# Two-layer conditioned network: gated FFNs, pooling, two attentions, state-space scan

A Trainium2 kernel in raw Bass, and a series of changes to it. Each change is traced through the code, then its result is given.

Weights arrive as a stream of units: the sync queue loads each into one of four landing slots, the Scalar engine (ACT) writes its high part, the Vector engine its low part, and the Tensor engine (PE) multiplies the parts. Results collect in the PSUM buffers `acc4`, `tiles`, `nrm` and `mods`, which ACT and the Vector engine read out; the counts `freed["a"]` and `freed["d"]` follow the reads of `tiles`. The FFNs run as unrolled ends around `Fori` loops, while the attentions, the state-space steps and the gates are fully unrolled, with later weight units split ahead by `ahead()`. Pool prepares tables, constants and some rotary products. All order between engines, and much of the order within one, comes from semaphores whose counts follow unit, tile, head-pair and part numbers.

## The inputs

The reference program's inputs, by name, type and shape:

~~~text
x: float32 [1, 256, 1024]
c: float32 [1, 1024]
ada_w: float32 [2, 1024, 9216]
ada_b: float32 [2, 9216]
norm_g: float32 [2, 3, 1024]
ffn_w_in: float32 [2, 2, 1024, 5632]
ffn_w_out: float32 [2, 2, 2816, 1024]
pool_w: float32 [1, 4, 256, 256]
pool_scale: float32 [1, 1024]
kv_norm: float32 [1024]
kv_ada_w: float32 [1024, 2048]
kv_ada_b: float32 [2048]
w_kv: float32 [1024, 2048]
k_norm: float32 [128]
w_q: float32 [1, 1024, 1024]
q_norm: float32 [1, 128]
w_o: float32 [1, 1024, 1024]
c_2: float32 [1, 1024]
positions_2: int32 [1, 256]
w_ada_2: float32 [1, 1024, 3072]
b_ada_2: float32 [1, 3072]
g_pre_2: float32 [1, 1024]
w_in_2: float32 [1, 1024, 5664]
ssm_log_dt_2: float32 [1, 64]
ssm_a_re_2: float32 [1, 64, 64]
ssm_a_im_2: float32 [1, 64, 64]
ssm_b_re_2: float32 [1, 64, 64, 16]
ssm_b_im_2: float32 [1, 64, 64, 16]
ssm_c_re_2: float32 [1, 64, 16, 64]
ssm_c_im_2: float32 [1, 64, 16, 64]
ssm_d_2: float32 [1, 1024]
w_glu_2: float32 [1, 1024, 2048]
b_glu_2: float32 [1, 2048]
g_q_norm_2: float32 [1, 256]
w_q_up_2: float32 [1, 256, 1536]
g_kv_norm_2: float32 [1, 256]
w_kv_up_2: float32 [1, 256, 2048]
w_br_ssm_2: float32 [1, 1024, 1024]
w_br_mla_2: float32 [1, 1024, 1024]
w_out_2: float32 [1, 1024, 1024]
g_post_2: float32 [1, 1024]
~~~

## The kernel

This version passes the check below. Parts that the changes do not touch are left out, as marked.

~~~python
from contextlib import ExitStack
import numpy as np
import concourse.bass as bass
from concourse import mybir
F32 = mybir.dt.float32
F32R = mybir.dt.float32r
I32 = mybir.dt.int32
ALU = mybir.AluOpType
ACT = mybir.ActivationFunctionType
AX = mybir.AxisListType.X
P = 128
D = 1024
KT = D // P
T = 256
FFN_TILES = 22
WIDTH = 1024
EPS = 1e-6
HEADS_1, HEAD_DIM = 8, 128
HEADS_2, QK_2, V_2 = 16, 96, 64
TWO_PI = 6.283185307179586
PHASES = [("ffn0", 66), ("pool", 2), ("ffn1", 66), ("kv", 16), ("ffn2", 66), ("q", 8), ("o", 8), ("ffn3", 66),
          ("lat", 4), ("kr", 1), ("u", 8), ("qup", 4), ("kvup", 4), ("zm", 8), ("glm", 8), ("brm", 8),
          ("zs", 8), ("gls", 8), ("glu", 16), ("brs", 8), ("out", 8)]
UNIT, N_UNITS = {}, 0
# ... lines 25 to 27 left out
FFN_BASE = [UNIT[f"ffn{f}"] for f in range(4)]
RING, LAND = 4, 4
GW = 512
N_G = 46
G_PRE, G_POOL = 4, 1
G_FIRST = [1, 1, 1, 0]
SEGMENTS = [[(5, "silu")], [(5, "silu")], [(5, "silu")], [(1, "silu"), (3, "c2"), (1, None)]]
G_FFN = [4, 16, 27, 38]
M_LAYER = [0, 88]
M_KV, M_2 = 72, 160
N_MOD = 184
TILES = [("ffn0", 22, "d"), ("pool", 8, "d"), ("ffn1", 22, "d"), ("k", 8, "a"), ("ffn2", 22, "d"),
# ... lines 40 to 42 left out
TILE, OWNER = {}, []
# ... lines 44 to 46 left out
TILE_UNITS = {"pool": ("pool", 0, 4), "k": ("kv", 0, 1), "qup": ("qup", 0, 2), "kvup": ("kvup", 0, 3),
# ... lines 48 to 64 left out
def freed_count(o):
    return OWNER[o], OWNER[:o + 1].count(OWNER[o])
VEC, NV = {}, 0
# ... lines 68 to 72 left out
CON, NC_ = {}, 0
# ... lines 74 to 77 left out
POOL_W = (2, 4, 8, 16)
PAD = 16
CH = 32
NCH = T // CH
GATES = [(_name, _n) for _name in ("glm", "brm", "zs", "gls") for _n in range(KT)]
def zm_tile(n):
    return TILE["att2+zm"] + 2 * n + 1
def att2_tile(g):
    return TILE["att2+zm"] + 2 * g
def g_unit(base, j):
    return base + (2 * j if j < 2 else 3 * j - 1)
def o_unit(base, j):
    return base + (65 if j == FFN_TILES - 1 else 3 * j + 4)
def build_program(nc, stream, gstream, vecs_d, cons_d, mask2_d, xin, pos_d, ssm_b, ssm_c, out):
    with ExitStack() as ctx:
        def sb(name, shape, dt=F32):
            return ctx.enter_context(nc.sbuf_tensor(name, shape, dt))
        def sem(name):
            return ctx.enter_context(nc.semaphore(name))
# ... lines 97 to 170 left out
        acc4 = ctx.enter_context(nc.psum_tensor("acc4", [P, 4, 512], F32))
        tiles = ctx.enter_context(nc.psum_tensor("tiles", [P, 2, 512], F32))
        nrm = ctx.enter_context(nc.psum_tensor("nrm", [P, 512], F32))
        mods = ctx.enter_context(nc.psum_tensor("mods", [P, 512], F32))
# ... lines 175 to 187 left out
        b_in, c_in, mask_in, out_st = sem("b_in"), sem("c_in"), sem("mask_in"), sem("out_st")
        freed = {"d": sem("freed_d"), "a": sem("freed_a")}
        part_done = sem("part_done")
        x_upd = sem("x_upd")
        sq_done, nrm_done, rt_done = sem("sq_done"), sem("nrm_done"), sem("rt_done")
        t_done, xh_done, xl_done = sem("t_done"), sem("xh_done"), sem("xl_done")
        silu_done, hh_done, h_done = sem("silu_done"), sem("hh_done"), sem("h_done")
        dve_s, act_s, pool_s = sem("dve_s"), sem("act_s"), sem("pool_s")
        csilu_done, ang_done, sin_done = sem("csilu_done"), sem("ang_done"), sem("sin_done")
        hcos_done = sem("hcos_done")
        hread_done, v_done = sem("hread_done"), sem("v_done")
        hsq_done, hs_done, hrt_done = sem("hsq_done"), sem("hs_done"), sem("hrt_done")
        kn_done, hrot_done, rope_done = sem("kn_done"), sem("hrot_done"), sem("rope_done")
        s_done, sm_done, mx_done, ex_done = sem("s_done"), sem("sm_done"), sem("mx_done"), sem("ex_done")
        pn_done, pt_done, pe_done = sem("pn_done"), sem("pt_done"), sem("pe_done")
        af_done, ah_done, al_done = sem("af_done"), sem("ah_done"), sem("al_done")
        lsq_done, lsum_done, lrt_done = sem("lsq_done"), sem("lsum_done"), sem("lrt_done")
        krot_done, kr_done, kb_done = sem("krot_done"), sem("kr_done"), sem("kb_done")
        qrot_done, qrope_done = sem("qrot_done"), sem("qrope_done")
# ... lines 207 to 217 left out
        def wait_freed(eng, o):
            who, n = freed_count(o)
            eng.wait_ge(freed[who], n)
        def vec(name, a=0, n=1):
            return vecs[:, VEC[name] + a:VEC[name] + a + n]
        def con(name, n):
            return cons[:, CON[name]:CON[name] + n]
        ident, ones = con("ident", P), con("ones", P)
        cos1, sin1 = con("cos1", T), con("sin1", T)
        STAGE = [(M_LAYER[0], 8 + M_LAYER[0], ("norm_g", 0)), (24, 32, ("norm_g", 8)), (48, 56, ("norm_g", 16)),
                 (M_KV, M_KV + 8, ("kv_norm", 0)), (88, 96, ("norm_g", 24)), (112, 120, ("norm_g", 32)),
                 (136, 144, ("norm_g", 40)), (M_2, M_2 + 8, ("g_pre", 0))]
        SPLITS = {0: 1, 1: 2, 2: 3, 3: 4, 4: 5, 5: 6, 6: 7, 7: 8}
        def wait_bank(eng, o):
            if o >= 2:
                who, n = freed_count(o - 2)
                eng.wait_ge(freed[who], n)
        def load_unit(sp, u, slot, i=0):
            if u >= LAND:
                sp.wait_ge(lo_done, i * 12 + (u - LAND + 1))
            sp.dma_start(land[:, slot], stream[i * 12 + u]).then_inc(landed[slot], 16)
        def split_hi(act, u, i=0):
            act.wait_ge(landed[u % LAND], i * (16 * 12 // LAND) + 16 * (u // LAND + 1))
# ... lines 241 to 243 left out
        def split_lo(dve, u, i=0):
            dve.wait_ge(hi_done, i * 12 + (u + 1))
            nc.vector.tensor_tensor(w_lo[:, u % RING], land[:, u % LAND], w_hi[:, u % RING].bitcast(F32),
                                    ALU.subtract).then_inc(lo_done, 1)
        def products(pe, outs, pairs, start=True, stop=True, **kw):
            last = None
            for n, (lh, ll, rh, rl) in enumerate(pairs):
# ... lines 251 to 255 left out
        def w_tile(u, a, n):
            return w_hi[:, u % RING, a:a + n], w_lo[:, u % RING, a:a + n]
        block = ctx.enter_context(nc.Block())
        @block.sync
        def _(sp):
            def g_load(b, i=0):
                if b >= 2:
                    sp.wait_ge(g_done, i * 2 + (b - 1))
                sp.dma_start(g_land[:, b % 2], gstream[i * 2 + b]).then_inc(g_landed[b % 2], 16)
            def units(name, n):
                for u in range(UNIT[name], UNIT[name] + n):
                    load_unit(sp, u, u % LAND)
            n_first = CON["ones"] + P
            sp.dma_start(vecs[:], vecs_d).then_inc(vec_in, 16)
            g_load(0)
            sp.dma_start(cons[:, 0:n_first], cons_d[:, 0:n_first]).then_inc(one_in, 16)
            g_load(1)
            sp.dma_start(x[:], xin).then_inc(x_in, 16)
            g_load(2)
            g_load(3)
            sp.dma_start(cons[:, n_first:], cons_d[:, n_first:]).then_inc(con_in, 16)
            for k in range(LAND):
                load_unit(sp, k, k)
            sp.dma_start(pos_i[64:96].bitcast(I32), pos_d).then_inc(pos_in, 16)
            for f in range(4):
                base, b = FFN_BASE[f], G_FFN[f]
# ... lines 282 to 299 left out
                    g_load(G_PRE + 11)
                    units("pool", 2)
                elif f == 1:
                    units("kv", 16)
                elif f == 2:
                    units("q", 8)
                    units("o", 8)
            wait_freed(sp, TILE["att1"] + 3)
            sp.dma_start(con("mask", 2 * T), mask2_d).then_inc(mask_in, 16)
            for name, n in PHASES[8:13]:
                units(name, n)
            sp.wait_ge(al_done, 4)
            sp.wait_ge(kb_done, 1)
            sp.dma_start(c_raw, ssm_c).then_inc(c_in, 16)
            units("zm", 8)
            units("glm", 6)
            wait_tile(sp, att2_tile(7))
            sp.dma_start(b_sb, ssm_b).then_inc(b_in, 16)
            for u in range(UNIT["glm"] + 6, N_UNITS):
                load_unit(sp, u, u % LAND)
            for k in range(KT):
                sp.wait_ge(fin_done, k + 1)
                sp.dma_start(out[:, k], x[:, k]).then_inc(out_st, 16)
            sp.wait_ge(out_st, 16 * KT)
        @block.tensor
        def _(pe):
            def reduce_block(b, i=0):
                pe.wait_ge(g_done, i * 2 + (b + 1))
                for q in range(4):
                    m = nc.tensor.matmul(mods[:, bass.ds(i * 8 + (4 * b + q), 1)],
                                         g_acc[:, b % 2, q * P:(q + 1) * P], ones[:, 0:1], start=True, stop=True)
                m.then_inc(g_red, 1)
            def sum_squares(n):
                if n:
                    pe.wait_ge(rt_done, n)
                for k in range(KT):
                    pe.wait_ge(sq_done, KT * n + k + 1)
                    m = nc.tensor.matmul(nrm[:, 0:T], ones, t_buf[:, k], start=(k == 0), stop=(k == KT - 1))
                m.then_inc(nrm_done, 1)
            def column_unit(u, o, hi, lo, split_sem=None, before=0, n_out=P):
                wait_bank(pe, o)
                pe.wait_ge(lo_done, u + 1)
                for k in range(KT):
                    if split_sem is not None:
                        pe.wait_ge(split_sem, before + k + 1)
                    m = products(pe, tiles[0:n_out, o % 2, 0:T],
                                 [(*w_tile(u, k * n_out, n_out), hi[:, k], lo[:, k])], start=(k == 0), stop=(k == KT - 1))
                m.then_inc(used, 1)
# ... lines 348 to 370 left out
            def ffn(f, stage):
                base, o0, b = FFN_BASE[f], TILE[f"ffn{f}"], G_FFN[f]
                nd = OWNER[:o0].count("d")
                for j in range(2):
                    wait_bank(pe, o0 + j)
                    gate_unit(base, j, g_unit(base, j), 0, SPLITS[stage] if j == 0 else None)
                    up_unit(j, g_unit(base, j) + 1, 0)
                if f == 2:
                    pe.wait_ge(v_done, 2)
                out_unit(f, 0, o_unit(base, 0), 0, 0)
                if G_FIRST[f]:
                    reduce_block(b)
                    b += 1
                j0 = 2
                for reps, vector in SEGMENTS[f]:
                    with pe.Fori(0, reps) as i:
                        for m in range(4):
                            j = j0 + m
                            u = g_unit(base, j)
                            pe.wait_ge(freed["d"], i * 4 + (nd + j - 1))
                            gate_unit(base, j, u, i)
                            up_unit(j, u + 1, i)
                            out_unit(f, j - 1, u + 2, i, 4)
                            if vector and m % 2 == 1:
                                reduce_block(b + m // 2, i)
                    j0 += 4 * reps
                    b += 2 * reps if vector else 0
                out_unit(f, FFN_TILES - 1, o_unit(base, FFN_TILES - 1), 0, 0)
            def head_sum(n):
# ... lines 400 to 403 left out
                pe.wait_ge(hsq_done, n + 1)
                nc.tensor.matmul(nrm[:], ones, rope_sq, start=True, stop=True).then_inc(hs_done, 1)
            def head_rot(n):
                pe.wait_ge(hrt_done, min(n + 2, 4 * (n // 4) + 4))
                if n % 4 == 3:
                    pe.wait_ge(hread_done, n)
                pe.wait_ge(kn_done, n + 1)
                nc.tensor.matmul(nrm[:], con("rot1", P), rope_kn, start=True, stop=True).then_inc(hrot_done, 1)
            def head_steps(n0, h):
                if h in (5, 7, 9, 11):
                    head_rot(n0 + (h - 5) // 2)
                if h in (2, 4, 6, 8):
                    head_sum(n0 + h // 2 - 1)
# ... lines 417 to 457 left out
                        beside(g)
            pe.wait_ge(one_in, 16)
            reduce_block(0)
            reduce_block(1)
            sum_squares(0)
            for b in range(2, G_PRE):
                reduce_block(b)
            ffn(0, 0)
            sum_squares(1)
            for q in range(2):
                u = UNIT["pool"] + q
                pe.wait_ge(lo_done, u + 1)
                for g in range(2):
                    for n in range(2):
                        o = TILE["pool"] + 4 * q + 2 * g + n
                        k0 = 4 * q + 2 * g
                        wait_bank(pe, o)
                        pe.wait_ge(xl_done, KT * (SPLITS[1] - 1) + k0 + 2)
                        m = products(pe, tiles[:, o % 2, 0:T],
                                     [(*w_tile(u, (2 * g + k) * 256 + n * P, P), x_hi[:, k0 + k], x_lo[:, k0 + k])
                                      for k in range(2)])
                        m.then_inc(used if (g, n) == (1, 1) else part_done, 1)
            reduce_block(G_PRE + 11)
            sum_squares(2)
            ffn(1, 2)
            sum_squares(3)
            for h in range(HEADS_1):
                column_unit(UNIT["kv"] + h, TILE["k"] + h, x_hi, x_lo, xl_done if h == 0 else None,
                            KT * (SPLITS[3] - 1))
                head_steps(0, h)
            for k in range(KT):
                u = UNIT["kv"] + 8 + k
# ... lines 490 to 504 left out
            head_steps(4, 11)
            attention(0, 4, lambda g: TILE["att1"] + g, qT, kT, v1, P, P, ws1, lambda g: pe.wait_ge(rope_done, 4 + g + 1))
            for n in range(KT):
                if n == 0:
# ... lines 509 to 525 left out
            wait_freed(pe, TILE["kr"])
            nc.tensor.matmul(acc4[0:QK_2, 2, 0:T], rot2, kr_buf[0:QK_2, 0], start=True, stop=True).then_inc(krot_done, 1)
            for n in range(2, KT):
                column_unit(UNIT["u"] + n, TILE["u"] + n, x_hi, x_lo)
            for n in range(4):
                u = UNIT["qup"] + n
                pe.wait_ge(lo_done, u + 1)
                if n == 0:
                    pe.wait_ge(al_done, 4)
                for pair in range(2):
                    o = TILE["qup"] + 2 * n + pair
# ... lines 537 to 542 left out
            for n in range(4):
# ... lines 544 to 556 left out
                    m = products(pe, tiles[:, o % 2, tt * T:(tt + 1) * T],
                                 [(a_hi[:, 2 + k, tt * P:(tt + 1) * P], a_lo[:, 2 + k, tt * P:(tt + 1) * P],
                                   *(w[:, u % RING, k * 512:(k + 1) * 512].rearrange("p (h c) -> p h c", c=P)[:, :, V_2:P]
                                     for w in (w_hi, w_lo))) for k in range(2)])
                m.then_inc(used, 1)
                for g in (2 * n, 2 * n + 1):
                    wait_freed(pe, TILE["qup"] + g)
                    if g >= 2:
                        pe.wait_ge(qrope_done, g - 1)
                    nc.tensor.matmul(acc4[0:QK_2, 2 + g % 2], rot2, q2[0:QK_2, 2 * g:2 * g + 2], start=True,
                                     stop=True).then_inc(qrot_done, 1)
            attention(4, 8, att2_tile, q2, k2, v2, QK_2, V_2, ws2, lambda g: (
                pe.wait_ge(qrope_done, g + 1), pe.wait_ge(kb_done, 1), wait_freed(pe, TILE["kvup"] + 11)),
                lambda g: column_unit(UNIT["zm"] + g, zm_tile(g), x_hi, x_lo))
            def ssm_b_step(s):
                if s == 0:
                    pe.wait_ge(b_in, 16)
                if s >= 2:
                    pe.wait_ge(bu_free, s - 1)
                f, jj = s // 2, 2 * (s % 2)
                for j in range(2):
                    r = 32 * (jj + j)
# ... lines 579 to 615 left out
        def _(act):
            chain = [0]
            def link(ins):
                chain[0] += 1
                ins.then_inc(act_s, 1)
                act.wait_ge(act_s, chain[0])
# ... lines 622 to 624 left out
            def squares(n, ready):
                nc.scalar.activation(eps_root, con("eps", 1), ACT.Sqrt)
                for k in range(KT):
                    ready(k)
                    nc.scalar.square(t_buf[:, k], x[:, k]).then_inc(sq_done, 1)
                act.wait_ge(nrm_done, n + 1)
                nc.scalar.activation(rx, nrm[:, 0:T], ACT.Sqrt, bias=con("eps", 1), scale=1.0 / D).then_inc(rt_done, 1)
            def norm_hi(stage):
                n = SPLITS[stage] - 1
                for k in range(KT):
                    act.wait_ge(t_done, KT * n + k + 1)
                    nc.scalar.activation(x_hi[:, k], t_buf[:, k], ACT.Identity,
                                         bias=coef[:, stage, 8 + k:9 + k]).then_inc(xh_done, 1)
            def silu_step(f, j, u, i, per):
                act.wait_ge(used, i * 12 + (u + 1))
                if j >= 2 or per:
                    nd = OWNER[:TILE[f"ffn{f}"]].count("d")
                    if nd + j - 1 > 0:
                        act.wait_ge(freed["d"], i * per + (nd + j - 1))
                nc.scalar.activation(silu_b[:, j % 2], tiles[:, j % 2, 0:T], ACT.Silu).then_inc(silu_done, 1)
            def ffn(f, pre):
                base = FFN_BASE[f]
                for s in range(pre, 4):
                    split_hi(act, base + s)
                split_hi(act, base + 4)
                silu_step(f, 0, base + 1, 0, 0)
                j0 = 2
                for reps, _ in SEGMENTS[f]:
                    with act.Fori(0, reps) as i:
                        for m in range(4):
                            u = g_unit(base, j0 + m)
                            for s in range(3):
                                split_hi(act, u + s, i)
                            silu_step(f, j0 + m - 1, g_unit(base, j0 + m - 1) + 1, i, 4)
                    j0 += 4 * reps
                split_hi(act, o_unit(base, 21))
                silu_step(f, 21, g_unit(base, 21) + 1, 0, 0)
# ... lines 662 to 671 left out
            def head_steps(n0, h, o0, heads):
                if h < HEADS_1 and h % 2:
                    wait_freed(act, o0 + h)
                    head_square(n0 + h // 2, heads[:, h - 1:h + 1])
                if h in (2, 4, 6, 8):
                    head_root(n0 + h // 2 - 1)
            def evacuate(o, src, dst, func=ACT.Copy, **kw):
                wait_tile(act, o)
                nc.scalar.activation(dst, src, func, **kw).then_inc(freed["a"], 1)
            def tile_of(name, n):
                return tiles[:, (TILE[name] + n) % 2, 0:T]
            def exps(n, g, ws, scale):
                sm, pt = ws[g % 2]
                act.wait_ge(mx_done, n + 1)
                for r in range(4):
                    nc.scalar.activation(sm[:, r], sm[:, r], ACT.Exp, bias=att_s[:, g % 2, 4 + r:5 + r], scale=scale,
                                         accum_out=att_s[:, g % 2, 8 + r:9 + r]).then_inc(ex_done, 1)
            def probs_t(n, g, ws, tile):
                sm, pt = ws[g % 2]
                act.wait_ge(pt_done, n + 1)
                if g >= 2:
                    wait_tile(act, tile(g - 2))
                nc.scalar.copy(pt, acc4[:, 2:4, 0:384]).then_inc(pe_done, 1)
# ... lines 695 to 710 left out
            for i, k in enumerate((6, 7, 0, 1, 2, 3, 4, 5)):
                act.wait_ge(pw_done, i + 1)
                nc.scalar.activation(win_h[:, k, PAD:], win_h[:, k, PAD:], ACT.Identity,
                                     bias=coef[:, 1, 8 + k:9 + k]).then_inc(ph_done, 1)
            for k in range(0, KT, 2):
                act.wait_ge(t_done, KT + k + 2)
                nc.scalar.copy(x_hi[:, k:k + 2], t_buf[:, k:k + 2]).then_inc(xh_done, 2)
            for s in range(1, 3):
                split_hi(act, UNIT["ffn1"] + s)
# ... lines 720 to 730 left out
            act.wait_ge(used, UNIT["ffn2"])
            nc.scalar.copy(v1[:, 0], acc4[:, 0:2].rearrange("p a b -> p (a b)")).then_inc(v_done, 1)
            norm_hi(4)
            ffn(2, 4)
# ... lines 735 to 742 left out
            def att_hi(g):
                wait_tile(act, TILE["att1"] + g)
                nc.scalar.copy(a_hi[:, 2 * g:2 * g + 2],
                               tiles[:, (TILE["att1"] + g) % 2].rearrange("p (h t) -> p h t", h=2)).then_inc(ah_done, 2)
            exps(0, 0, ws1, HEAD_DIM ** -0.5)
            exps(1, 1, ws1, HEAD_DIM ** -0.5)
# ... lines 749 to 763 left out
            next_unit = [UNIT["lat"] + 4]
            def ahead(n=1):
                for _ in range(n):
                    if next_unit[0] < N_UNITS:
                        split_hi(act, next_unit[0])
                        next_unit[0] += 1
# ... lines 770 to 778 left out
            for n in range(KT):
# ... lines 780 to 784 left out
                if n == 3:
                    for k in range(4):
                        act.wait_ge(af_done, k + 1)
                        nc.scalar.copy(a_hi[:, k], lat_n[:, k]).then_inc(ah_done, 1)
            for g in range(8):
# ... lines 790 to 796 left out
                    h = 4 * n + 2 * pair
                    evacuate(o, tiles[0:64, o % 2].rearrange("p (h t) -> p h t", h=2), k2[0:64, h:h + 2])
                o = TILE["kvup"] + 3 * n + 2
                evacuate(o, tiles[:, o % 2].rearrange("p (t c) -> p t c", t=2), v2[:, :, 256 * n:256 * (n + 1)])
                ahead()
            exps(4, 0, ws2, QK_2 ** -0.5)
            exps(5, 1, ws2, QK_2 ** -0.5)
            for g in range(8):
                probs_t(4 + g, g, ws2, att2_tile)
                if g:
                    evacuate(zm_tile(g - 1), tiles[:, zm_tile(g - 1) % 2, 0:T], zm[:, g - 1])
                    ahead()
                if g + 2 < 8:
                    exps(6 + g, g + 2, ws2, QK_2 ** -0.5)
            evacuate(zm_tile(7), tiles[:, zm_tile(7) % 2, 0:T], zm[:, 7])
            ahead()
            wait_freed(act, zm_tile(7))
            nc.scalar.activation(zm, zm, ACT.Silu).then_inc(zm_done, 1)
            for n in range(KT):
                act.wait_ge(af_done, 4 + n + 1)
                nc.scalar.copy(a_hi[:, n], t_buf[:, n]).then_inc(ah_done, 1)
            def gelu_tile(f):
                act.wait_ge(yp_done, f + 1)
                nc.scalar.activation(gel[:, f], gel[:, f], ACT.Gelu_apprx_tanh).then_inc(gel_done, 1)
            def gelu_hi(f):
# ... lines 822 to 850 left out
            for n in range(KT):
                ahead()
                act.wait_ge(af_done, 12 + n + 1)
                nc.scalar.copy(a_hi[:, n], mrg[:, n]).then_inc(ah_done, 1)
            for n in range(KT):
                evacuate(TILE["out"] + n, tile_of("out", n), o_raw[:, n])
                ahead()
                wait_freed(act, TILE["out"] + n)
                nc.scalar.square(t_buf[:, n], o_raw[:, n]).then_inc(sq_done, 1)
            act.wait_ge(nrm_done, 8)
            nc.scalar.activation(rx, nrm[:, 0:T], ACT.Sqrt, bias=con("eps", 1), scale=1.0 / D).then_inc(rt_done, 1)
        @block.vector
        def _(dve):
            chain = [0]
            blocks = [G_PRE]
            V = nc.vector
            def link(ins):
                chain[0] += 1
                ins.then_inc(dve_s, 1)
                dve.wait_ge(dve_s, chain[0])
# ... lines 871 to 885 left out
            def hidden(f, j, i, per):
                base, nd = FFN_BASE[f], OWNER[:TILE[f"ffn{f}"]].count("d")
                J = FFN_TILES * f + j
# ... lines 889 to 913 left out
            def root(n):
                dve.wait_ge(rt_done, n + 1)
                link(V.reciprocal(rx, rx))
            def norm_t(stage):
                for k in range(KT):
                    V.scalar_tensor_tensor(out=t_buf[:, k], in0=x[:, k], scalar=coef[:, stage, k:k + 1], in1=rx,
                                           op0=ALU.mult, op1=ALU.mult).then_inc(t_done, 1)
                    if k >= 1:
                        norm_lo(stage, k - 1)
                norm_lo(stage, KT - 1)
# ... lines 924 to 932 left out
            def ffn(f, stage, pre, gate_col, ahead_units):
                base, b = FFN_BASE[f], G_FFN[f]
                for s in range(pre, 5):
                    split_lo(dve, base + s)
                hidden(f, 0, 0, 0)
                if G_FIRST[f]:
                    g_block(b)
                    b += 1
                j0 = 2
                for reps, vector in SEGMENTS[f]:
                    with dve.Fori(0, reps) as i:
                        for m in range(4):
                            j, u = j0 + m, g_unit(base, j0 + m)
                            for s in range(3):
                                split_lo(dve, u + s, i)
                                if vector:
                                    g_part(b + m // 2, 4 * (m % 2) + s, vector, i)
                            hidden(f, j - 1, i, 4)
                            if vector:
                                g_part(b + m // 2, 4 * (m % 2) + 3, vector, i)
                    j0 += 4 * reps
                    b += 2 * reps if vector else 0
                blocks[0] = b
                split_lo(dve, o_unit(base, 21))
                hidden(f, 21, 0, 0)
                for u in ahead_units:
                    split_lo(dve, u)
                gate_coef(stage, gate_col, 0.5)
                for k in range(KT):
                    if k < KT - 2:
                        dve.wait_ge(y_bank, 3 * f + k // 2 + 1)
                    else:
                        dve.wait_ge(used, base + 66)
                    update(k, yT[k], stage, x_upd)
# ... lines 967 to 979 left out
            def rng(name, a, b):
                return range(UNIT[name] + a, UNIT[name] + b)
# ... lines 982 to 985 left out
            def pooled_lo(g):
                dve.wait_ge(t_done, KT + 2 * g + 2)
                dve.wait_ge(xh_done, KT + 2 * g + 2)
                V.tensor_tensor(x_lo[:, 2 * g:2 * g + 2], t_buf[:, 2 * g:2 * g + 2],
# ... lines 990 to 1007 left out
            for g in range(3):
# ... lines 1009 to 1012 left out
                link(V.tensor_tensor(t2[:, :, 0:16], src[:, :, PAD:PAD + 16], cnt, ALU.mult))
                V.tensor_tensor(t2[:, :, 0:16], t2[:, :, 0:16], h2[:, :, PAD:PAD + 16], ALU.subtract).then_inc(t_done, 2)
                if g:
                    pooled_lo(g - 1)
# ... lines 1017 to 1021 left out
                wait_tile(dve, TILE["pool"] + k)
                update(k, tiles[:, k % 2, 0:T], 1, freed["d"])
                if k in (2, 5):
                    split_lo(dve, UNIT["ffn1"] + 1 + k // 5)
            norm_coef(2)
            root(2)
            norm_t(2)
            ffn(1, 2, 3, 64, rng("kv", 0, 4))
            def head_norm(n, raw, weight):
                if n:
                    dve.wait_ge(hcos_done, n)
                dve.wait_ge(hrt_done, n + 1)
                link(V.reciprocal(rh[:], rh[:]))
                V.scalar_tensor_tensor(out=rope_kn, in0=raw, scalar=weight, in1=rh[:].rearrange("p (h t) -> p h t", h=2),
                                       op0=ALU.mult, op1=ALU.mult).then_inc(kn_done, 1)
            def head_rope(n, raw):
                dve.wait_ge(hrot_done, n + 1)
                m = V.tensor_tensor(rope_t[:, 1], nrm[:].rearrange("p (h t) -> p h t", h=2),
                                    sin1.unsqueeze(1).to_broadcast([P, 2, T]), ALU.mult)
                m.then_inc(hread_done, 1)
                dve.wait_ge(hread_done, n + 1)
                dve.wait_ge(hcos_done, n + 1)
                V.tensor_tensor(raw, rope_t[:, 0], rope_t[:, 1], ALU.add).then_inc(rope_done, 1)
            def head_steps(n0, h, heads, weight):
                if h in (5, 7, 9, 11):
                    n = (h - 5) // 2
                    head_rope(n0 + n, heads[:, 2 * n:2 * n + 2])
                if h in (3, 5, 7, 9):
                    n = (h - 3) // 2
                    head_norm(n0 + n, heads[:, 2 * n:2 * n + 2], weight)
            norm_coef(3)
# ... lines 1053 to 1058 left out
            dve.wait_ge(used, UNIT["ffn2"])
            V.tensor_copy(v1[:, 1], acc4[:, 2:4].rearrange("p a b -> p (a b)")).then_inc(v_done, 1)
            norm_t(4)
            ffn(2, 4, 4, 104, rng("q", 0, 4))
            def scores_max(n, g, ws):
                sm, pt = ws[g % 2]
                scale = HEAD_DIM ** -0.5 if n < 4 else QK_2 ** -0.5
                dve.wait_ge(s_done, n + 1)
                if g >= 2:
                    dve.wait_ge(pt_done, n - 1)
                V.tensor_tensor(sm.rearrange("p (h q) t -> p h (q t)", h=2), acc4[:, 0:2],
                                con("mask", 2 * T).unsqueeze(1).to_broadcast([P, 2, 2 * T]), ALU.add).then_inc(sm_done, 1)
                dve.wait_ge(sm_done, n + 1)
                link(V.tensor_reduce(att_s[:, g % 2, 0:4], sm, AX, ALU.max))
                V.tensor_scalar(att_s[:, g % 2, 4:8], att_s[:, g % 2, 0:4], -scale, None, ALU.mult).then_inc(mx_done, 1)
# ... lines 1074 to 1109 left out
            next_unit = [UNIT["lat"] + 4]
            def ahead(n=1):
                for _ in range(n):
                    if next_unit[0] < N_UNITS:
                        split_lo(dve, next_unit[0])
                        next_unit[0] += 1
            def a_part(k, src, ah, signal):
                dve.wait_ge(ah_done, ah)
                V.tensor_tensor(a_lo[:, k], src, a_hi[:, k].bitcast(F32), ALU.subtract).then_inc(signal, 1)
# ... lines 1119 to 1122 left out
            R = slice(64, 96)
            for n in range(KT):
                ahead()
                if n == 2:
                    dve.wait_ge(lrt_done, 1)
                    link(V.reciprocal(rh[:], rh[:]))
                    for k in range(4):
                        V.scalar_tensor_tensor(out=lat_n[:, k], in0=lat_raw[:, k],
                                               scalar=vec("g_q", k) if k < 2 else vec("g_kv", k - 2),
                                               in1=rh[:, (k // 2) * T:(k // 2 + 1) * T], op0=ALU.mult,
                                               op1=ALU.mult).then_inc(af_done, 1)
                if n == 4:
                    dve.wait_ge(krot_done, 1)
# ... lines 1136 to 1138 left out
                    V.tensor_tensor(kr_buf[R, 1], kr_buf[R, 1], kr_buf[R, 2], ALU.add).then_inc(kr_done, 1)
                    dve.wait_ge(af_done, 4)
                    for k in range(4):
                        a_part(k, lat_n[:, k], 8 + k + 1, al_done)
            for n in range(4):
                ahead()
            def q_rope(g):
                pair = q2[0:QK_2, 2 * g:2 * g + 2]
                c2, s2 = (rope2[:, n].unsqueeze(1).to_broadcast([QK_2, 2, T]) for n in range(2))
                if g:
                    dve.wait_ge(qrope_done, g)
                dve.wait_ge(qrot_done, g + 1)
                V.tensor_tensor(rope_t[0:QK_2, 0], pair, c2, ALU.mult)
                link(V.tensor_tensor(rope_t[0:QK_2, 1], acc4[0:QK_2, 2 + g % 2].rearrange("p (h t) -> p h t", h=2), s2, ALU.mult))
                V.tensor_tensor(pair, rope_t[0:QK_2, 0], rope_t[0:QK_2, 1], ALU.add).then_inc(qrope_done, 1)
            for n in range(4):
                ahead()
                q_rope(2 * n)
                q_rope(2 * n + 1)
            def att2_out(g):
                wait_tile(dve, att2_tile(g))
                V.tensor_copy(ym[:, g], tiles[:, att2_tile(g) % 2, 0:T]).then_inc(freed["d"], 1)
            dve.wait_ge(mask_in, 16)
            scores_max(4, 0, ws2)
            scores_max(5, 1, ws2)
            normalise(4, 0, ws2)
            for g in range(8):
                if g + 1 < 8:
                    normalise(5 + g, g + 1, ws2)
                if g + 2 < 8:
                    scores_max(6 + g, g + 2, ws2)
                att2_out(g)
                if g:
                    ahead()
            wait_freed(dve, att2_tile(7))
            dve.wait_ge(zm_done, 1)
            for n in range(KT):
                V.tensor_tensor(t_buf[:, n], ym[:, n], zm[:, n], ALU.mult).then_inc(af_done, 1)
            dve.wait_ge(af_done, 4 + KT)
            def ssm_step(s):
                f, jj = s // 2, 2 * (s % 2)
                cs, sn = rot_t[s % 2][:, 0], rot_t[s % 2][:, 1]
                v, (m0, m1) = ssm_v[s % 2], ssm_m[s % 2]
                bur, bui = acc4[:, jj:jj + 2, 0:T], acc4[:, jj:jj + 2, T:2 * T]
                dve.wait_ge(tab_done, s + 1)
                dve.wait_ge(bu_done, s + 1)
                if s >= 2:
                    dve.wait_ge(y_done, s - 1)
                V.tensor_tensor(v[:, 0], bur, cs, ALU.mult)
                V.tensor_tensor(m0, bui, sn, ALU.mult)
                V.tensor_tensor(v[:, 1], bui, cs, ALU.mult)
                link(V.tensor_tensor(m1, bur, sn, ALU.mult))
                V.tensor_tensor(v[:, 0], v[:, 0], m0, ALU.add).then_inc(bu_free, 1)
                link(V.tensor_tensor(v[:, 1], v[:, 1], m1, ALU.subtract))
                for c in range(2):
                    for j in range(2):
                        mag = ssm_s[:, 1, 4 * f + jj + j:4 * f + jj + j + 1].to_broadcast([P, T])
                        m = V.tensor_tensor_scan(v[:, c, j], mag, v[:, c, j], 0.0, ALU.mult, ALU.add)
                    if c == 0:
                        m.then_inc(vs_done, 1)
                link(m)
                link(V.scalar_tensor_tensor(out=m0, in0=v[:, 1], scalar=-1.0, in1=sn, op0=ALU.mult, op1=ALU.mult))
                V.tensor_tensor(v[:, 1], v[:, 1], cs, ALU.mult).then_inc(zz_done, 1)
            def y_tile(f):
                dve.wait_ge(y_done, 2 * f + 2)
                V.scalar_tensor_tensor(out=gel[:, f], in0=uT[:, f], scalar=vec("ssm_d", f),
                                       in1=nrm[:, (f % 2) * T:(f % 2 + 1) * T], op0=ALU.mult, op1=ALU.add).then_inc(yp_done, 1)
            for s in range(16):
                ssm_step(s)
                if s == 0:
                    ahead()
                    for n in range(KT):
                        a_part(n, t_buf[:, n], 13 + n, al_done)
                if s >= 2 and s % 2 == 0:
                    y_tile(s // 2 - 1)
                for nm, n in GATES[2 * s:2 * s + 2]:
                    ahead()
                    if nm == "brm":
                        wait_tile(dve, TILE["brm"] + n)
                        wait_freed(dve, TILE["glm"] + n)
                        V.tensor_tensor(mrg[:, n], tiles[:, (TILE["brm"] + n) % 2, 0:T], mrg[:, n],
                                        ALU.mult).then_inc(freed["d"], 1)
# ... lines 1221 to 1226 left out
            for n in range(KT):
# ... lines 1228 to 1234 left out
                if n:
                    dve.wait_ge(xh_done, KT * SPLITS[7] + n)
                    V.tensor_tensor(x_lo[:, n - 1], gel[:, n - 1], x_hi[:, n - 1].bitcast(F32),
                                    ALU.subtract).then_inc(xl_done, 1)
            dve.wait_ge(xh_done, KT * SPLITS[7] + KT)
            V.tensor_tensor(x_lo[:, 7], gel[:, 7], x_hi[:, 7].bitcast(F32), ALU.subtract).then_inc(xl_done, 1)
            for n in range(KT):
                wait_tile(dve, TILE["brs"] + n)
                V.tensor_tensor(gel[:, n], tiles[:, (TILE["brs"] + n) % 2, 0:T], gs_t[:, n], ALU.mult).then_inc(freed["d"], 1)
                wait_freed(dve, TILE["brs"] + n)
                V.tensor_tensor(mrg[:, n], mrg[:, n], gel[:, n], ALU.add).then_inc(af_done, 1)
                ahead()
                if n:
                    a_part(n - 1, mrg[:, n - 1], 28 + n, al_done)
            a_part(7, mrg[:, 7], 36, al_done)
            ahead(KT)
            dve.wait_ge(g_red, N_G)
            link(V.tensor_tensor(coef[:, 8, 24:32], mods[:, 176:184], vec("bias", 176, 8), ALU.add))
            link(V.tensor_tensor(coef[:, 8, 0:8], coef[:, 8, 24:32], vec("g_post", 0, 8), ALU.mult))
            root(7)
            for k in range(KT):
                V.scalar_tensor_tensor(out=t_buf[:, k], in0=o_raw[:, k], scalar=coef[:, 8, k:k + 1], in1=rx,
                                       op0=ALU.mult, op1=ALU.mult).then_inc(t_done, 1)
                if k:
                    dve.wait_ge(t_done, KT * SPLITS[7] + k)
                    V.tensor_tensor(x[:, k - 1], x[:, k - 1], t_buf[:, k - 1], ALU.add).then_inc(fin_done, 1)
            dve.wait_ge(t_done, KT * SPLITS[7] + KT)
            V.tensor_tensor(x[:, 7], x[:, 7], t_buf[:, 7], ALU.add).then_inc(fin_done, 1)
        @block.gpsimd
        def _(pool):
            chain = [0]
            G = nc.gpsimd
            def link(ins):
                chain[0] += 1
                ins.then_inc(pool_s, 1)
                pool.wait_ge(pool_s, chain[0])
            def cmul(out_, a, b, tmp, last=None):
# ... lines 1272 to 1294 left out
            S = lambda n: ssm_s[:, n]
# ... lines 1296 to 1336 left out
            R = slice(64, 96)
            pool.wait_ge(pos_in, 16)
            pool.wait_ge(con_in, 16)
            link(G.tensor_copy(tmp_a[R], pos_i[R].bitcast(I32)))
# ... lines 1341 to 1350 left out
                link(G.tensor_tensor(dst[:, :, PAD:], src[:, :, PAD:], src[:, :, PAD - sh:PAD + T - sh], ALU.add))
                src, dst = dst, (win_b[:, 4:6] if level % 2 == 0 else win_a[:, 6:8])
            h2, t2 = win_h[:, 6:8], t_buf[:, 6:8]
            link(G.tensor_scalar(t2, src[:, :, PAD:], 1.0 / 16, None, ALU.mult))
            cnt = cons[:, CON["cnt"] + 48:CON["cnt"] + 64].unsqueeze(1).to_broadcast([P, 2, 16])
            link(G.tensor_tensor(t2[:, :, 0:16], src[:, :, PAD:PAD + 16], cnt, ALU.mult))
            link(G.tensor_tensor(t2[:, :, 16:], t2[:, :, 16:], h2[:, :, PAD + 16:], ALU.subtract))
            pool.wait_ge(t_done, KT + 6)
            G.tensor_tensor(t2[:, :, 0:16], t2[:, :, 0:16], h2[:, :, PAD:PAD + 16], ALU.subtract).then_inc(t_done, 2)
            for n in range(8):
                pool.wait_ge(kn_done, n + 1)
                if n:
                    pool.wait_ge(rope_done, n)
                G.tensor_tensor(rope_t[:, 0], rope_kn, cos1.unsqueeze(1).to_broadcast([P, 2, T]),
                                ALU.mult).then_inc(hcos_done, 1)
            pool.wait_ge(hcos_done, 8)
            pool.wait_ge(kr_done, 1)
            G.tensor_copy(k2[64:96], kr_buf[64:96, 1].unsqueeze(1).to_broadcast([32, HEADS_2, T])).then_inc(kb_done, 1)
            pool.wait_ge(c_in, 16)
            for half in (slice(0, 16), slice(16, 32)):
                fr, fi = (ssm_s[:, n, half].unsqueeze(2).to_broadcast([P, 16, 32]) for n in (13, 14))
                tmp = rh[:].rearrange("p (a b) -> p a b", b=32)
                re, im, cr, ci = c_raw[:, 0, half], c_raw[:, 1, half], cc[:, 0, half], cc[:, 1, half]
                link(G.tensor_tensor(cr, re, fr, ALU.mult))
                link(G.tensor_tensor(tmp, im, fi, ALU.mult))
# ... lines 1376 to 1420 left out
def constants():
# ... lines 1422 to 1434 left out
    put("cos1", np.tile(np.cos(ang), (2, 1)).astype(np.float32))
    put("sin1", np.tile(np.sin(ang), (2, 1)).astype(np.float32))
# ... lines 1437 to 1441 left out
    put("cnt", np.tile(np.concatenate([1.0 / np.minimum(t + 1, w) for w in POOL_W]).astype(np.float32), (P, 1)))
    inv2 = (10000.0 ** (-np.arange(0, 32, 2, dtype=np.float32) / 32)).astype(np.float32)
    c[64:96, CON["invf"]] = np.tile(inv2, 2)
    c[:, CON["eps"]] = EPS
    return c, mask2
def kernel(**inp):
# ... lines 1448 to 1495 left out
    arrays = {
        "stream": stream, "gstream": gstream, "vecs": vecs, "cons": cons, "mask2": mask2,
        "x_t": a["x"][0].T.reshape(KT, P, T).transpose(1, 0, 2),
        "pos": np.tile(a["positions_2"], (32, 1)).astype(np.int32), "ssm_b": ssm_b, "ssm_c": ssm_c,
# ... lines 1500 to 1502 left out
    args = [nc.dram_tensor(f"in_{name}", v.shape, mybir.dt.from_np(v.dtype), kind="ExternalInput").ap()
            for name, v in arrays.items()]
    out = nc.dram_tensor("out_t", (P, KT, T), F32, kind="ExternalOutput").ap()
# ... lines 1506 to 1509 left out
~~~

## The check

Each version is built for the chip and then run in the instruction-level simulator with its race detector on. The run must end, and the outputs must be finite and agree with the reference within bounds. A version can fail by a data race (a PSUM bank conflict among them), a semaphore race, a deadlock, NaN or inf, wrong values, a read of memory that it has not written, or a refusal by the build. The simulator fills memory that was never written with NaN and refuses most reads of bytes that still belong to an earlier tile.

## Change 1, to the kernel above

~~~diff
--- before.py
+++ after.py
@@ -563,10 +563,10 @@
                     wait_freed(pe, TILE["qup"] + g)
                     if g >= 2:
                         pe.wait_ge(qrope_done, g - 1)
-                    nc.tensor.matmul(acc4[0:QK_2, 2 + g % 2], rot2, q2[0:QK_2, 2 * g:2 * g + 2], start=True,
+                    nc.tensor.matmul(acc4[0:QK_2, g % 2], rot2, q2[0:QK_2, 2 * g:2 * g + 2], start=True,
                                      stop=True).then_inc(qrot_done, 1)
             attention(4, 8, att2_tile, q2, k2, v2, QK_2, V_2, ws2, lambda g: (
-                pe.wait_ge(qrope_done, g + 1), pe.wait_ge(kb_done, 1), wait_freed(pe, TILE["kvup"] + 11)),
+                pe.wait_ge(qrope_done, 8), pe.wait_ge(kb_done, 1), wait_freed(pe, TILE["kvup"] + 11)),
                 lambda g: column_unit(UNIT["zm"] + g, zm_tile(g), x_hi, x_lo))
             def ssm_b_step(s):
                 if s == 0:
@@ -1149,7 +1149,7 @@
                     dve.wait_ge(qrope_done, g)
                 dve.wait_ge(qrot_done, g + 1)
                 V.tensor_tensor(rope_t[0:QK_2, 0], pair, c2, ALU.mult)
-                link(V.tensor_tensor(rope_t[0:QK_2, 1], acc4[0:QK_2, 2 + g % 2].rearrange("p (h t) -> p h t", h=2), s2, ALU.mult))
+                link(V.tensor_tensor(rope_t[0:QK_2, 1], acc4[0:QK_2, g % 2].rearrange("p (h t) -> p h t", h=2), s2, ALU.mult))
                 V.tensor_tensor(pair, rope_t[0:QK_2, 0], rope_t[0:QK_2, 1], ALU.add).then_inc(qrope_done, 1)
             for n in range(4):
                 ahead()
~~~

The change moves the rotation products of `q2` from `acc4` banks 2 and 3 to banks 0 and 1, and makes layer 2's attention wait for `qrope_done` at 8 instead of `g + 1`. Two things are to be checked: whether all earlier readers of `acc4` banks 0 and 1 finish before the first rotation product, and whether `qrope_done` at 8 puts every `q_rope` read before the first scores.

In layer 1, `scores_max` reads `acc4[:, 0:2]` on the Vector engine and then waits for `sm_done`, so each read is finished before that engine goes on. The copy into `v1[:, 0]` on ACT is covered by `pe.wait_ge(v_done, 2)` in `ffn(2, 4)`'s products. The FFN `update` calls are Vector instructions ahead of the `lat_n` parts. PE waits `pe.wait_ge(al_done, 4)` in the `qup` loop, and the fourth increment is that of `a_part` for `k` = 3, behind all those Vector reads in a queue that the Trainium skill's PSUM page calls strict FIFO. Both banks are idle at the first rotation product. Later ones wait for `qrope_done` at `g - 1`, so `q_rope(g - 2)` has left bank `g % 2`.

The first scores overwrite both banks. Each of eight `q_rope` calls raises `qrope_done` on the add issued after `link` has waited for the bank read. At 8, the reads of `q_rope(6)` and `q_rope(7)` are finished. PE issues all eight rotation products before `attention(4, 8, ...`, and `scores_max(4, 0, ws2)` follows the `q_rope` loop, so 8 needs no scores.

Verdict: it passes the check.

Result: the version passed the check.

## Change 2, on top of change 1

~~~diff
--- before.py
+++ after.py
@@ -1168,13 +1168,16 @@
                 if g + 2 < 8:
                     scores_max(6 + g, g + 2, ws2)
                 att2_out(g)
-                if g:
-                    ahead()
+                ahead()
             wait_freed(dve, att2_tile(7))
             dve.wait_ge(zm_done, 1)
             for n in range(KT):
                 V.tensor_tensor(t_buf[:, n], ym[:, n], zm[:, n], ALU.mult).then_inc(af_done, 1)
-            dve.wait_ge(af_done, 4 + KT)
+                if n:
+                    dve.wait_ge(af_done, 4 + n)
+                    a_part(n - 1, t_buf[:, n - 1], 12 + n, al_done)
+            dve.wait_ge(af_done, 12)
+            a_part(7, t_buf[:, 7], 20, al_done)
             def ssm_step(s):
                 f, jj = s // 2, 2 * (s % 2)
                 cs, sn = rot_t[s % 2][:, 0], rot_t[s % 2][:, 1]
~~~

The change calls `ahead()` on the Vector engine for every `g` of layer 2's attention and adds `a_part` calls between the `t_buf` products before `ssm_step`. Two things are to be checked: whether each `ahead()` gets its `hi_done` without a cycle of waits, and whether every `a_part` writes `a_lo` while no product reads it, with `al_done` reaching each waiter's count only when that waiter's data is ready.

The Vector engine's attention loop now makes eight `ahead()` calls instead of seven. Ahead of the call in iteration `g` stand `normalise(5 + g, ...)` and `scores_max(6 + g, ...)`, which are what ACT needs for `exps(6 + g, ...)` and `probs_t` of `5 + g` before its own `ahead()` in the next iteration. No circle of waits arises there.

Each new `a_part` waits for ACT's copy of its part, `ah_done` at 13 to 20, and the eight calls raise `al_done` from 4 to 12. The loop under `if s == 0:` still stands. Its `ah_done` counts are already met, so it adds eight more: `al_done` is 20 after `ssm_step(0)` with only 12 parts prepared.

The `28 + n` of the `mrg` calls puts 28 copies into `a_hi` before `mrg`. Twenty are layer 1's eight, four `lat_n` and eight `t_buf` parts, which leaves eight for `gelu_hi`. Counts 13 to 20 of `al_done` belong to that set, yet `y_tile(0)` first runs at `s == 2`. A product waiting on one of the counts 17 to 20 is no longer ordered behind ACT's write of `a_hi`: a data race, and on a chip a read of old parts.

Verdict: it fails with a data race.

Result: the version failed with a data race.

~~~text
RaceCondition: Single-core race (core 0)
READ(a_hi) without proper synchronization with prior op WRITE(a_hi) which is Activation instruction #786, but this READ is only synchronized with Activation instructions through #780.
Prior Instruction I-9602 : ACT TensorCopy wait:S[gel_done]>=5 out=[dt.float32r@a_hi_set+1024:[[2048, 128], [1, 256]]] in=[dt.float32@arena_set+15360:[[20480, 128], [1, 256]]]  update:S[ah_done]++1
Current Instruction I-7200 :  PE Matmult wait:S[al_done]>=17 out=[dt.float32@tiles_set+512:[[1024, 128], [1, 256]]] in=[dt.float32r@a_hi_set+1024:[[2048, 128], [1, 256]], dt.float32r@w_hi_set+3584:[[4096, 128], [1, 128]]] start_tensor_calc=False stop_tensor_calc=False tile_size=(128, 128) tile_position=(0, 0) 
~~~

## Change 3, on top of change 1

~~~diff
--- before.py
+++ after.py
@@ -1028,19 +1028,18 @@
             norm_t(2)
             ffn(1, 2, 3, 64, rng("kv", 0, 4))
             def head_norm(n, raw, weight):
-                if n:
-                    dve.wait_ge(hcos_done, n)
                 dve.wait_ge(hrt_done, n + 1)
                 link(V.reciprocal(rh[:], rh[:]))
                 V.scalar_tensor_tensor(out=rope_kn, in0=raw, scalar=weight, in1=rh[:].rearrange("p (h t) -> p h t", h=2),
                                        op0=ALU.mult, op1=ALU.mult).then_inc(kn_done, 1)
+                dve.wait_ge(kn_done, n + 1)
+                V.tensor_tensor(rope_t[:, 0], rope_kn, cos1.unsqueeze(1).to_broadcast([P, 2, T]), ALU.mult)
             def head_rope(n, raw):
                 dve.wait_ge(hrot_done, n + 1)
                 m = V.tensor_tensor(rope_t[:, 1], nrm[:].rearrange("p (h t) -> p h t", h=2),
                                     sin1.unsqueeze(1).to_broadcast([P, 2, T]), ALU.mult)
                 m.then_inc(hread_done, 1)
                 dve.wait_ge(hread_done, n + 1)
-                dve.wait_ge(hcos_done, n + 1)
                 V.tensor_tensor(raw, rope_t[:, 0], rope_t[:, 1], ALU.add).then_inc(rope_done, 1)
             def head_steps(n0, h, heads, weight):
                 if h in (5, 7, 9, 11):
~~~

The change computes the cosine product into `rope_t[:, 0]` on the Vector engine in `head_norm` and removes that engine's two waits on `hcos_done`. Two things are to be checked: whether `head_norm` rewrites `rope_kn` only after every reader of the previous pair has finished, and whether every write of `rope_t[:, 0]`, on any engine, is ordered against the other writes and the read in `head_rope`.

`head_norm(n)` writes `rope_kn` and raises `kn_done` to `n + 1`. PE reads it in `head_rot(n)`, and `head_rope(n)` waits for `hrot_done` at `n + 1` before `head_norm(n + 1)`, so that reader is covered. Pool's loop still stands and also reads `rope_kn`. With `dve.wait_ge(hcos_done, n)` gone, the Vector engine rewrites `rope_kn` without waiting for that read.

For `rope_t[:, 0]`, the Vector engine waits for `kn_done` at `n + 1` and issues its cosine product. Pool waits for the same count, plus `rope_done` for `n` above 0, and issues the same product into the same bytes. At `n` = 0 one increment releases both. The Vector product carries no increment, and the only wait left on `hcos_done` is Pool's own at 8, so neither write is ordered against the other. That is a data race at the first pair.

The `rope_kn` fault needs `head_norm(1)`, so it is met later. The two writes at `n` = 0 carry equal values and alone would not harm a chip. A Pool product of one pair that landed over the Vector engine's product of the next pair would.

Verdict: it fails with a data race.

Result: the version failed with a data race.

~~~text
RaceCondition: Single-core race (core 0)
WRITE(arena) without proper synchronization with prior op WRITE(arena) which is DVE instruction #614, but this WRITE is only synchronized with DVE instructions through #613.
Prior Instruction I-10584 : DVE TensorTensor wait:S[kn_done]>=1 out=[dt.float32@arena_set+15360:[[20480, 128], [1, 512]]] in=[dt.float32@arena_set+14848:[[20480, 128], [1, 512]], dt.float32@cons_set+481:[[1570, 128], [0, 2], [1, 256]]] op=AluOpType.mult 
Current Instruction I-12847 :  PL TensorTensor wait:S[kn_done]>=1 out=[dt.float32@arena_set+15360:[[20480, 128], [1, 512]]] in=[dt.float32@arena_set+14848:[[20480, 128], [1, 512]], dt.float32@cons_set+481:[[1570, 128], [0, 2], [1, 256]]] op=AluOpType.mult  update:S[hcos_done]++1
~~~
